# A change to a kernel

A Trainium2 kernel in raw Bass. Each change is traced through the code before it is run; then its result is given, and at the end why.

## The inputs

From the reference program:

~~~python
D_MODEL = 1024
BATCH = 1
SEQ = 256
DEPTH = 2
DEC_BATCH = 8
DEC_SEQ = 8
PAST_LEN = 2048
PAGE_SIZE = 128
GLA_HEADS = 4
GLA_DK = 64
GLA_DV = 128
GLA_RANK = 16
GLA_TAU = 16.0
GLA_CHUNK = 64
SB_HEADS = 4
SB_DIM = 64
SB_BLOCK = 128
SB_BIAS_INIT = -8.0
CONV_CH = 256
CONV_WIDTH = 31
D_FF = 2816
EPS = 1e-6
GLA_QK = GLA_HEADS * GLA_DK
GLA_V = GLA_HEADS * GLA_DV
SB_W = SB_HEADS * SB_DIM
MIX_WIDTH = GLA_V + SB_W + CONV_CH
IN_SIZES = (GLA_QK, GLA_QK, GLA_V, GLA_V, GLA_RANK, SB_W, SB_W, SB_W, 2 * CONV_CH)
IN_COLS = sum(IN_SIZES)
kernel_name = "hymba_gla_stickbreak_conformer_macaron_step"
_drawn_inputs = setup_inputs
def setup_inputs(seed: int = 0) -> dict:
    key = jax.random.key(seed)
    keys = jax.random.split(key, 32)
    f32 = jnp.float32
    nrm = lambda i, shape, scale: jax.random.normal(keys[i], shape, f32) * scale
    gain = lambda i, shape: 1.0 + 0.02 * jax.random.normal(keys[i], shape, f32)
    n_pages = PAST_LEN // PAGE_SIZE
    n_used = DEC_BATCH * n_pages
    n_pool = n_used + (n_used + 3) // 4
    page_table = jax.random.permutation(keys[4], n_pool)[:n_used].reshape(DEC_BATCH, n_pages).astype(jnp.int32)
    L, D, F = DEPTH, D_MODEL, D_FF
    return {
        'x_prompt': nrm(0, (BATCH, SEQ, D), 1.0),
        'x_sample': nrm(1, (DEC_BATCH, DEC_SEQ, D), 1.0),
        'cache_sb_k': nrm(2, (L, n_pool, PAGE_SIZE, SB_HEADS, SB_DIM), 1.0),
        'cache_sb_v': nrm(3, (L, n_pool, PAGE_SIZE, SB_HEADS, SB_DIM), 1.0),
        'page_table': page_table,
        'state_gla': nrm(5, (L, DEC_BATCH, GLA_HEADS, GLA_DK, GLA_DV), 1.0),
        'state_conv': nrm(6, (L, DEC_BATCH, CONV_WIDTH - 1, CONV_CH), 0.5),
        'ffn1_norm_pre': gain(7, (L, D)),
        'ffn1_norm_post': gain(8, (L, D)),
        'ffn1_w_gate': nrm(9, (L, D, F), D ** -0.5),
        'ffn1_w_up': nrm(10, (L, D, F), D ** -0.5),
        'ffn1_w_down': nrm(11, (L, F, D), F ** -0.5),
        'mix_norm_pre': gain(12, (L, D)),
        'mix_norm_post': gain(13, (L, D)),
        'w_in': nrm(14, (L, D, IN_COLS), D ** -0.5),
        'gla_w_a2': nrm(15, (L, GLA_RANK, GLA_QK), GLA_RANK ** -0.5),
        'gla_b_a': nrm(16, (L, GLA_QK), 0.1),
        'gla_norm': gain(17, (L, GLA_V)),
        'sb_bias': SB_BIAS_INIT + nrm(28, (L, SB_HEADS), 0.1),
        'conv_w': nrm(18, (L, CONV_WIDTH, CONV_CH), CONV_WIDTH ** -0.5),
        'conv_b': nrm(19, (L, CONV_CH), 0.02),
        'conv_norm_g': gain(20, (L, CONV_CH)),
        'conv_norm_b': nrm(21, (L, CONV_CH), 0.02),
        'w_out': nrm(22, (L, MIX_WIDTH, D), MIX_WIDTH ** -0.5),
        'ffn2_norm_pre': gain(23, (L, D)),
        'ffn2_norm_post': gain(24, (L, D)),
        'ffn2_w_gate': nrm(25, (L, D, F), D ** -0.5),
        'ffn2_w_up': nrm(26, (L, D, F), D ** -0.5),
        'ffn2_w_down': nrm(27, (L, F, D), F ** -0.5),
    }
def setup_inputs(seed=0):
    import zlib
    import numpy as np
    out = dict(_drawn_inputs(seed))
    spreads = {}
    factors = {'ffn1_norm_post': 2.881,
     'gla_norm': 14.361,
     'sb_bias': 8.0,
     'conv_norm_g': 16.857,
     'conv_norm_b': 16.859,
     'ffn2_norm_pre': 3.912,
     'ffn2_norm_post': 16.243,
     'mix_norm_post': 3.111}
    for name, (base, spread) in spreads.items():
        noise = np.random.default_rng([zlib.crc32(name.encode()), seed]).standard_normal(out[name].shape)
        drawn = base * np.exp(spread * noise) if base else spread * noise
        out[name] = __import__('jax').numpy.asarray(drawn.astype(out[name].dtype))
    for name, factor in factors.items():
        out[name] = (out[name] * factor).astype(out[name].dtype)
    return out
~~~

## The kernel

This version passes the check below. Parts that the changes do not touch are left out, as marked.

~~~python
from contextlib import ExitStack
import numpy as np
import concourse.bass as bass
from concourse import mybir
ALU = mybir.AluOpType
ACT = mybir.ActivationFunctionType
F32 = mybir.dt.float32
F32R = mybir.dt.float32r
U8 = mybir.dt.uint8
I32 = mybir.dt.int32
P = 128
D = 1024
# ... lines 13 to 65 left out
        n += a.shape[1]
        parts.append(full)
    put("ident", np.eye(P))
    put("mean_d", np.full((P, P), 1.0 / D))
    put("mean_dv", np.full((P, P), 1.0 / DV))
    put("mean_ch", np.full((P, P), 1.0 / 256))
    put("ones", np.ones((P, P)))
    put("from_here", (i[:, None] >= i[None, :]).astype(np.float32))
    seg = np.ones(T)
    seg[[0, P]] = 0
    seg[TP::DT] = 0
    put("gla_keep", np.tile(seg, (P, 1)))
    put("causal", np.where(i[:, None] < i[None, :], 0, NEG))
    b, t = i[:TS] // DT, i[:TS] % DT
    qbatch, qhead, qt_ = i // 32, i // DT % H, i % DT
    mask = [np.where((b[None, :] == G * g + qbatch[:, None]) & (t[None, :] < qt_[:, None]), 0, NEG) for g in range(DB // G)]
    put("new_mask", np.concatenate(mask, 1))
    put("head_of", (qhead[:, None] == np.arange(H)[None, :]).astype(np.float32))
    put("batch_of", (b[:, None] == np.arange(DB)[None, :]).astype(np.float32))
    put("eps", np.full((P, 1), EPS))
    level = np.zeros((P, 8, P), np.uint8)
    level[:, 0] = np.eye(P)
    for n_, w in enumerate(LEVELS):
        s, q = i[:, None], i[None, :]
        level[:, n_ + 1] = (s // (2 * w) == q // (2 * w)) & (s % (2 * w) < w) & (q % (2 * w) >= w)
    return np.concatenate(parts, 1), at, level.reshape(P, 8 * P)
CONST, AT, LEVEL = constants()
SEMAPHORES = """
wa2_cleared const_loaded x_loaded0 x_loaded1 x_stored x_turned x_placed pre_loaded pre_turned pre_placed par_loaded row_loaded state_loaded state_out st_out conv_out
w_loaded0 w_loaded1 w_loaded2 w_loaded3 w_loaded4 w_loaded5 w_loaded6 w_loaded7 w_hi w_lo w_used act_step dve_step par_turned par_placed
par_ready sq_ready sx_done x_mean f7_ready gate_r gt_ready r_ready h_hi h_lo v_turned v_placed x_ready gate_act gate_up gu_hi gu_lo f_ready
fsq_ready ss_done post_mean zin_act zin_dve glu_ready cleared cst_turned cst_placed rs_placed sk_turned sk_placed
cso_turned cso_placed loga_pre loga_x loga_neg loga_l b_ready qk_d qk_e qk_ready qk_used att_done rect_done gates_ready khat_d khat_e khat_ready
knat_turned knat_ready knm_ready s1_prod st_prod s1_ready s2_ready st_done o_prod o_sq o_mean o_r o_read o_done
conv_packed conv_y conv_mean conv_d conv_v conv_var conv_r conv_n conv_done
bq_ready qb_ready pz_prod pz_neg pz_l pz_sp pz_cum pz_lw pz_w po_done
zn_prod zn_neg zn_l zn_lw wn_ready wn_turned wn_placed
kn_loaded0 kn_loaded1 kx_turned kx_stored0 kx_stored1 kz_loaded ks_loaded0 ks_loaded1 kp_loaded0 kp_loaded1 vs_loaded0 vs_loaded1 vp_loaded0 vp_loaded1 kt_turned kt_copied kt_used
z_placed z_l lw_ready w_ready wt_turned wt_placed v_used po_prod oq_placed oq_turned so_done mix_hi mix_lo yf_turned yf_placed y7_placed yx_turned y_mean y_r y_placed
"""
def keys_loaded(l, it, parity):
    return 64 * (max(TURNED[l] - 1, 0) + sum(TURNED[l] <= i <= it and i % 2 == parity for i in range(ITS)))
def scored(l, it):
    return 2 * min(it + 1, TURNED[l]) + max(it + 1 - TURNED[l], 0)
def unit_of(l, it, b):
    return sum(ITS - n for n in TURNED[:l]) * G + (it - TURNED[l]) * G + b
def per_layer(l):
    n = dict(state_loaded=64, state_out=80, st_out=32, conv_out=48, cst_turned=1, cst_placed=4, rs_placed=2, cleared=9, zin_act=6,
             zin_dve=NIN - 6, glu_ready=2, loga_pre=1, loga_x=2, loga_neg=1, loga_l=1, b_ready=2, qk_d=7, qk_e=7, qk_ready=7, qk_used=12,
             att_done=20, rect_done=6, gates_ready=1, khat_d=2, khat_e=4, khat_ready=2, knat_turned=1, knat_ready=2, knm_ready=1,
             s1_prod=1, s1_ready=1, s2_ready=2, st_prod=4, st_done=16, o_prod=4, o_sq=4, o_mean=4, o_r=4, o_read=4, o_done=4, conv_packed=2,
             conv_y=1, conv_mean=1, conv_d=2, conv_v=2, conv_var=1, conv_r=1, conv_n=2, conv_done=2, bq_ready=1, qb_ready=4, pz_prod=1,
             pz_neg=3, pz_l=3, pz_sp=3, pz_cum=1, pz_lw=3, pz_w=3, po_prod=1, po_done=1, zn_prod=1, zn_neg=1, zn_l=1, zn_lw=1,
             wn_ready=1, wn_turned=1, wn_placed=1, sk_turned=1, sk_placed=2, cso_turned=1, cso_placed=2, v_turned=6, v_placed=18,
             kz_loaded=256 if TURNED[l] else 0, kp_loaded0=256 + 64 * max(TURNED[l] - 1, 0), kp_loaded1=256 + 64 * max(TURNED[l] - 1, 0),
             ks_loaded0=256 + keys_loaded(l, ITS, 0), ks_loaded1=256 + keys_loaded(l, ITS, 1),
             vs_loaded0=256, vs_loaded1=256, vp_loaded0=256, vp_loaded1=256,
             kt_turned=8 * TURNED[l], kt_copied=8 * TURNED[l], kt_used=scored(l, ITS - 1), z_placed=ITS, z_l=ITS, lw_ready=ITS, w_ready=ITS, wt_turned=ITS,
             wt_placed=ITS, v_used=2 * ITS, oq_placed=2, oq_turned=2, so_done=8, mix_hi=8, mix_lo=8)
    return n
def level_parts(n_):
    return n_ + 1 + min(n_ + 1, 4)
def level_copies(n_):
    return 2 * (min(n_ + 1, 6) + min(n_ + 1, 4))
def zin_done(at, m):
    if m < 13:
        return at("zin_dve", m + 1)
    return at("zin_act", m - 12) if m < 19 else at("zin_dve", m - 5)
def slots():
    slot = []
    for l in range(L):
        other = 4 * (l % 2)
        attn = 4 - other
        slot += [(u + other) % SLOTS for u in range(U_FFN)]
        slot += [attn + m if m < 4 else other + (m - 4) % 4 for m in range(NIN)]
        slot += [other + (n + 3) % 4 if n < 4 else attn + n - 4 for n in range(KD)]
        slot += [(u + other) % SLOTS for u in range(U_FFN)]
    return slot
SLOT = slots()
TURN = [SLOT[:u].count(SLOT[u]) for u in range(len(SLOT))]
# ... lines 146 to 156 stand in the diff
SCORE_BANK = (4, 2)
MEAN_BANK = (3, 5, 0, 1)
class Steps:
    def __init__(self, eng, own):
        self.eng, self.own, self.count, self.last = eng, own, {}, None
    def __call__(self, ins, sem=None):
        sem = self.own if sem is None else sem
        ins.then_inc(sem, 1)
        self.count[sem.name] = self.count.get(sem.name, 0) + 1
        self.last = (sem, self.count[sem.name])
        return ins
    def settle(self):
        self.eng.wait_ge(*self.last)
def splits(u):
    return u + 1 - sum(u >= l * U_END + U_IN + M_LR for l in range(L))
def tiles_of(u):
    v = u % U_END
    v = v - U_FFN2 if v >= U_FFN2 else v
    return DOWN[(v - 2 * FT) % 3][1] if 2 * FT <= v < U_FFN else KD
def build(nc, ins, outs):
    stack = ExitStack()
    top = [nc.sbuf_base + 31 & ~31]
    def sb(name, shape, dt=F32, at=None):
        size = int(np.prod(shape[1:])) * (1 if dt == U8 else 4)
        size = size + 31 & ~31
        where = top[0] if at is None else at[0]
        if at is None:
            top[0] += size
        else:
            at[0] += size
        return nc.alloc_sbuf_tensor_at(name, shape, dt, offset=where)
    const = sb("const", [P, CONST.shape[1]])
    level = sb("level", [P, 8, P], U8)
    xT = sb("xT", [P, KD, T])
    raw_at = top[0]
    raw = sb("raw", [P, SLOTS, 8, P])
    w_l = sb("w_l", [P, SLOTS, 8, P], F32R, at=[raw_at])
    w_at = top[0]
    w_h = sb("w_h", [P, SLOTS, 8, P], F32R)
    h_at = top[0]
    hh = sb("hh", [P, KD, T], F32R)
    hl = sb("hl", [P, KD, T], F32R)
    h_end = top[0]
    fT = sb("fT", [P, KD, T])
    sq_at = top[0]
    sq = sb("sq", [P, 2, T])
    ss_at = top[0]
    ss = sb("ss", [P, T])
    sx = sb("sx", [P, T])
    rs = sb("rs", [P, T])
    rln = sb("rln", [P, T])
    rsT = sb("rsT", [P, NT])
    ht_at = top[0]
    ht = sb("ht", [P, 2, T])
    par_all = sb("par_all", [P, L, NPAR])
    sbb_all = sb("sbb_all", [P, L, H])
    wa2_all = sb("wa2_all", [P, L, 256])
    pages = sb("pages", [1, DB * PAGES], I32)
    base = top[0]
    a = [base]
    guh = sb("guh", [P, FT, T], F32R, a)
    gul_at = a[0]
    gul = sb("gul", [P, FT, T], F32R, a)
    gul_end = a[0]
    sg = sb("sg", [P, 2, T], at=a)
    gt = sb("gt", [P, 2, T], at=a)
    gr = sb("gr", [P, 2, T], at=a)
    end_ffn = a[0]
    a = [base]
    qs = sb("qs", [P, 2, T], at=a)
    ks = sb("ks", [P, 2, T], at=a)
    svn = sb("svn", [P, NT, 256], at=a)
    ext = sb("ext", [P, 2, EXT], at=a)
    qb = sb("qb", [P, 2, DB * 32], at=a)
    bq = sb("bq", [P, 1], at=a)
    cso_p = sb("cso_p", [P, 256], at=[a[0]])
    zn = sb("zn", [P, DB // G, TS], at=a)
    tn = sb("tn", [P, DB // G, TS], at=a)
    sn = sb("sn", [P, DB // G, TS], at=a)
    wTn = sb("wTn", [P, DB // G, P], at=a)
# ... lines 237 to 297 left out
    sm = {name: stack.enter_context(nc.semaphore(name)) for name in SEMAPHORES.split()}
# ... lines 299 to 308 left out
    def all_stored(eng, l):
        if TURNED[l] < ITS:
            for half in range(2):
                eng.wait_ge(sm[f"kx_stored{half}"], 64 * (unit_of(l, ITS - 1, G - 1) + 1) // 2)
    def score_bank(l, it):
        return bank[4 if it < TURNED[l] else SCORE_BANK[it % 2]]
# ... lines 315 to 321 left out
    with nc.Block() as block:
        @block.sync
        def _(sp_):
# ... lines 325 to 331 left out
            def load(u, w, l, k0, c):
                slot, n = SLOT[u], tiles_of(u)
                if BEFORE[u] is not None:
                    sp_.wait_ge(sm["w_used"], BEFORE[u] + 1)
# ... lines 336 to 348 left out
            for l in range(L):
# ... lines 350 to 353 left out
                def load_in(m):
# ... lines 355 to 358 left out
                    sp_.wait_ge(sm["w_used"], BEFORE[u] + 1)
                    sp_.dma_start(raw[:, SLOT[u], 0, :].rearrange("p (k r) -> p k r", r=16), ins["w_in"][l, :, c:c + 16].rearrange("(k p) r -> p k r", p=P)).then_inc(w_loaded[SLOT[u]], 16)
                def keys(h):
                    if h % 2 == 0:
                        page_ids(sp_, ids, h // 2, (0, 1))
                    for b in (0, 1):
                        if h < 4:
                            sp_.wait_ge(sm["w_used"], U + U_IN + 4)
# ... lines 367 to 370 left out
                def keys_staged(it):
                    if it < 2:
                        sp_.wait_ge(sm["w_used"], U + U_IN + 4)
                    elif it < TURNED[l] + 2:
                        sp_.wait_ge(*at("kt_turned" if it % 2 == 0 else "kt_used", (8 if it % 2 == 0 else 2) * TURNED[l]))
# ... lines 376 to 381 left out
                def values(it):
                    page_ids(sp_, ids, it, (0, 1))
                    for half in range(2):
                        for b in (0, 1):
                            if it < 2 and TURNED[l] < ITS:
# ... lines 387 to 398 left out
                if TURNED[l]:
# ... lines 400 to 403 left out
                    keys_staged(1)
                load_in(8)
                load_in(9)
                for m in range(7, 20):
                    load_in(m + 3)
                    for h in range(4, 2 * TURNED[l]):
                        if SLOT_OF[h - 2] == m:
                            keys(h)
                    for it in range(max(TURNED[l], 2), ITS):
                        if m == (SCORED[l][it - 2] if it - 2 >= TURNED[l] else SLOT_OF[2 * TURNED[l] - 1] + it % 2):
                            keys_staged(it)
                for it in range(ITS):
                    values(it)
                    for n in {0: (0,), 1: (1, 2), 3: (3,)}.get(it, ()):
                        load(U + U_OUT + n, ins["w_out"], l, 0, n * P)
                sp_.wait_ge(*at("v_used", 2 * ITS - 2))
                for n in range(4, KD):
                    load(U + U_OUT + n, ins["w_out"], l, 0, n * P)
                ffn(U + U_FFN2, l, ins["ffn2_w_gate"], ins["ffn2_w_up"], ins["ffn2_w_down"])
            for g in range(2):
                c = slice(g * 512, (g + 1) * 512)
                for n in range(2):
                    sp_.wait_ge(sm["y_placed"], 3 * g + n + 1)
                    sp_.dma_start(outs["y_prompt"][0, n * P:(n + 1) * P, c], yt[:, n, c]).then_inc(sm["x_stored"], 16)
                sp_.wait_ge(sm["y_placed"], 3 * g + 3)
                sp_.dma_start(outs["y_sample"].rearrange("b t d -> (b t) d")[:, c], yt[TS:P, 2, c]).then_inc(sm["x_stored"], 16)
            sp_.wait_ge(sm["x_stored"], 96)
        @block.gpsimd
        def _(pool):
            pool.memset(wa2_all[:, :, :], 0.0).then_inc(sm["wa2_cleared"], 1)
            pool.wait_ge(sm["wa2_cleared"], 1)
            for l in range(L):
                for g in range(4):
                    pool.dma_start(wa2_all[32 * g:32 * g + 16, l, :], ins["gla_w_a2"][l]).then_inc(sm["row_loaded"], 16)
                pool.dma_start(sbb_all[:, l, :], ins["sb_bias"][l:l + 1].to_broadcast([P, H])).then_inc(sm["row_loaded"], 16)
            so = sm["state_out"]
            ids = [pool.alloc_register(f"pool_page{i}") for i in range(4 * G)]
            for l in range(L):
                U = l * U_END
                def at(name, n):
                    return sm[name], (per[name] if l else 0) + n
                def keys(h):
                    if h % 2 == 0:
                        page_ids(pool, ids, h // 2, (2, 3))
                    for i, b in enumerate((2, 3)):
                        if h < 4:
                            pool.wait_ge(sm["w_used"], U + U_IN + 4)
                        else:
                            pool.wait_ge(*at("kt_turned", 4 * (h - 2) + b + 1))
                        for j in range(2):
                            pool.dma_start(heads(kpg[l][:, h % 2, b, j, :]), page(pool, ids[4 * i + 2 * (h % 2) + j], ins["cache_sb_k"], l)).then_inc(sm[f"kp_loaded{h % 2}"], 16)
                def values(it):
                    page_ids(pool, ids, it, (2, 3))
                    for half in range(2):
                        for b in (2, 3):
                            if it < 2 and TURNED[l] < ITS:
                                pool.wait_ge(*at("kt_used", scored(l, ITS - 2 + it)))
                            elif it == 0:
                                pool.wait_ge(*at("kt_turned", 57 + 2 * b + half))
                            elif it == 1:
                                pool.wait_ge(*at("kt_used", 16))
                            else:
                                pool.wait_ge(*at("v_used", 2 * it - 3 + half))
                            for n in (2 * half, 2 * half + 1):
                                pool.dma_start(heads(vpg[l][it % 2][:, b, n, :]), page(pool, ids[4 * (b - 2) + n], ins["cache_sb_v"], l)).then_inc(sm[f"{'vp' if half else 'kp'}_loaded{it % 2}"], 16)
                def load_rows(g):
                    i = g - unit_of(l, TURNED[l], 0)
                    if g >= 2:
                        pool.wait_ge(sm["kx_turned"], g - 1)
                    page_ids(pool, ids, TURNED[l] + i // G, (i % G,))
                    for n in range(4):
                        pool.dma_start(kn_[32 * n:32 * n + 32, g % 2], quarter(pool, ids[n], ins["cache_sb_k"], l)).then_inc(sm[f"kn_loaded{g % 2}"], 16)
                def store_turned(g):
                    i = g - unit_of(l, TURNED[l], 0)
                    pool.wait_ge(sm["kx_turned"], g + 1)
                    for n in range(4):
                        pool.dma_start(turned_keys[l, TURNED[l] + i // G, i % G, :, :, n, :].rearrange("(r p) a s -> p a r s", p=32),
                                       kx_[32 * n:32 * n + 32, g % 2].rearrange("p (a r) s -> p a r s", a=2)).then_inc(sm[f"kx_stored{g % 2}"], 16)
                if l:
                    pool.wait_ge(sm["v_used"], l * per["v_used"])
# ... lines 484 to 490 stand in the diff
                    load_rows(g)
                for g in range(first, stop):
                    store_turned(g)
                    if g + 2 < stop:
                        load_rows(g + 2)
                all_stored(pool, l)
                if TURNED[l]:
                    page_ids(pool, ids, 0, range(G))
                    for h in range(2):
                        for b in range(G):
                            for j in range(2):
                                pool.dma_start(heads(kpz[:, h, b, j, :]), page(pool, ids[4 * b + 2 * h + j], ins["cache_sb_k"], l)).then_inc(sm["kz_loaded"], 16)
                pool.wait_ge(sm["w_used"], U + U_IN)
                for p_ in range(2):
                    pool.dma_start(st[:, :, p_, :], ins["state_gla"][l, :, 2 * p_:2 * p_ + 2].rearrange("b h k v -> (h k) b v")).then_inc(sm["state_loaded"], 16)
                for g in range(2):
                    pool.dma_start(cst[0:4 * HALO, g, :], ins["state_conv"][l, 4 * g:4 * g + 4].rearrange("b k c -> (b k) c")).then_inc(sm["state_loaded"], 16)
                pool.memset(ext[:, 0, 0:HALO], 0.0).then_inc(sm["cleared"], 1)
                pool.wait_ge(*at("cleared", 1))
                pool.memset(ext[:, 1, 0:HALO], 0.0).then_inc(sm["cleared"], 1)
                pool.wait_ge(*at("cleared", 2))
                pool.memset(qb[:, :, :], 0.0).then_inc(sm["cleared"], 1)
                pool.wait_ge(*at("cleared", 3))
                pool.memset(att[:, :, :, :], 0.0).then_inc(sm["cleared"], 1)
                pool.wait_ge(*at("cleared", 4))
                pool.memset(qt[:, :, :, :], 0.0).then_inc(sm["cleared"], 1)
                pool.wait_ge(*at("cleared", 5))
                pool.memset(kt[:, :, :, :], 0.0).then_inc(sm["cleared"], 1)
                pool.wait_ge(*at("cleared", 6))
                pool.memset(wTn[:, :, :], 0.0).then_inc(sm["cleared"], 1)
                pool.wait_ge(*at("cleared", 7))
                pool.memset(gv[TS:P, 2, :], 0.0).then_inc(sm["cleared"], 1)
                pool.wait_ge(*at("cleared", 8))
                pool.memset(svn[TS:P, 2, :], 0.0).then_inc(sm["cleared"], 1)
                def store_rows(name, t):
                    pool.dma_start(outs["prompt_sb_" + name][l, 0].rearrange("(n p) h d -> p n (h d)", p=P), t[:, 0:2, :]).then_inc(so, 16)
                    pool.dma_start(outs["sample_sb_" + name][l].rearrange("b t h d -> (b t) (h d)"), t[0:TS, 2, :]).then_inc(so, 16)
                for h in range(2, 2 * ITS):
                    if h < 2 * TURNED[l]:
                        keys(h)
                    if h == 8:
                        pool.wait_ge(*at("sk_placed", 2))
                        store_rows("k", skn)
                    if h == 10:
                        pool.wait_ge(*at("cso_placed", 2))
                        pool.dma_start(outs["prompt_conv_state"][l, 0], cso_p[0:HALO, :]).then_inc(sm["conv_out"], 16)
                        for g in range(2):
                            pool.dma_start(outs["sample_conv_state"][l, 4 * g:4 * g + 4].rearrange("b k c -> (b k) c"), cso[0:4 * HALO, g, :]).then_inc(sm["conv_out"], 16)
                    if h == 13:
                        pool.wait_ge(*at("v_placed", 6))
                        store_rows("v", svn)
                for it in range(ITS):
                    values(it)
                pool.wait_ge(*at("s2_ready", 2))
                pool.dma_start(outs["prompt_gla_state"][l, 0].rearrange("(p h) k v -> (h k) p v", p=2), s2[:, :, :]).then_inc(so, 16)
                pool.wait_ge(*at("st_done", 16))
                for p_ in range(2):
                    pool.dma_start(outs["sample_gla_state"][l, :, 2 * p_:2 * p_ + 2].rearrange("b h k v -> (h k) b v"), st[:, :, p_, :]).then_inc(sm["st_out"], 16)
            pool.wait_ge(sm["conv_out"], 48 * L)
            pool.wait_ge(so, 80 * L)
            pool.wait_ge(sm["st_out"], 32 * L)
        @block.tensor
        def _(pe):
            for j in range(KD):
                if j % 4 == 0:
                    pe.wait_ge(sm[f"x_loaded{j // 4}"], 48 if j == 0 else 32)
                if j >= 4:
                    pe.wait_ge(sm["x_placed"], j - 3)
                for n in range(NT):
                    rows = P if n < 2 else TS
                    ins_ = pe.transpose(bank[j % 4][:, n * P:n * P + rows], xn[0:rows, n, j * P:(j + 1) * P],
                                        cst_("ident", rows, rows))
                ins_.then_inc(sm["x_turned"], 1)
                if j == 1:
                    pe.wait_ge(sm["pre_loaded"], 16)
                    pe.transpose(bank[7][:, 256:264], parn[0:8, 0, :], cst_("ident", 8, 8)).then_inc(sm["pre_turned"], 1)
            def unit(u, out, rhs_h, rhs_l, k0=0, tiles=KD, part=None):
                slot, n = SLOT[u], tiles_of(u)
                pe.wait_ge(sm["w_lo"], u + 1)
                for k in part or range(n):
# ... lines 571 to 574 left out
                if k == n - 1:
                    last.then_inc(sm["w_used"], 1)
            def first_entry(banks):
                for q, b_ in enumerate(banks):
# ... lines 579 to 595 left out
                    last.then_inc(sm["w_used"], 1)
            def entry(u0, M, banks):
                for k in range(KD):
# ... lines 599 to 606 left out
                    for q, b_ in enumerate(banks):
                        last = pe.matmul(b_[:, 0:T], w_h[:, SLOT[u0 + q], k, :], hl[:, k, :], start=False, stop=(k == KD - 1))
                        if k == KD - 1:
                            last.then_inc(sm["w_used"], 1)
# ... lines 611 to 666 left out
            def ffn(k2, M, U0):
                g0 = FT * k2
# ... lines 669 to 672 left out
                for i in range(1, FT // 2):
                    for t in range(2):
                        if i >= 2:
                            pe.wait_ge(sm["gate_r"], g0 + 2 * (i - 2) + t + 1)
                        if k2 % 2 and i == t == 1:
                            pe.wait_ge(sm["st_done"], 16 * (k2 // 2) + 16)
                        if k2 % 2 and i == 1 and t == 0:
                            pe.wait_ge(sm["st_done"], 16 * (k2 // 2) + 8)
                        unit(U0 + 4 * i + 2 * t, ffn_bank(i, 2 * t)[:, 0:T], hh, hl)
                        if i == 1 and t == 0:
# ... lines 683 to 685 left out
                            if k2 % 2:
                                pe.wait_ge(sm["st_done"], 16 * (k2 // 2) + 12)
# ... lines 688 to 693 left out
                if k2 == 2 * L - 1:
# ... lines 695 to 729 left out
            for l in range(L):
# ... lines 731 to 826 left out
                def scores_staged(it):
# ... lines 828 to 831 left out
                    if it - 2 >= TURNED[l]:
                        pe.wait_ge(*at("z_placed", it - 1))
                    elif TURNED[l] and it % 2 == 0:
                        pe.wait_ge(*at("z_placed", it))
                    elif TURNED[l]:
                        pe.wait_ge(*at("kt_copied", 8 * TURNED[l]))
# ... lines 838 to 910 left out
                def values(it):
                    pe.wait_ge(*at("wt_placed", it + 1))
                    for j in range(4):
                        if j % 2 == 0:
                            if j == 0:
                                pe.wait_ge(*at(f"ks_loaded{it % 2}", keys_loaded(l, ITS, it % 2) + 64 * (it // 2 + 1)))
                                pe.wait_ge(*at(f"kp_loaded{it % 2}", 64 * max(TURNED[l] - 1, 0) + 64 * (it // 2 + 1)))
# ... lines 918 to 925 left out
                def gate_rows(u, out, part):
# ... lines 927 to 931 left out
                    if k == KD - 1:
                        last.then_inc(sm["w_used"], 1)
                entry(U + U_IN, M1, [in_bank(m) for m in range(4)])
                for m in range(4, NIN):
# ... lines 936 to 945 left out
                    hs = TURNS[l].get(m, (2 * ITS,))
                    h, last_h = hs[0], hs[-1]
                    if h < 2 * TURNED[l]:
                        turn_keys(h, (0, 1))
                    if m in TURNS[l] and 0 < h <= 2 * TURNED[l]:
                        scores(h - 1)
                    if m in SCORES_AT[l]:
                        scores_staged(SCORES_AT[l][m])
# ... lines 954 to 972 left out
                    if last_h < 2 * TURNED[l]:
# ... lines 974 to 1022 left out
                def out_part(first, stop, units=range(4)):
                    for i in range(first, stop):
                        k = MIX_ORDER[i]
                        pe.wait_ge(*at("mix_lo", i + 1))
                        for n in units:
# ... lines 1028 to 1033 left out
                            if i == KD - 1:
                                last.then_inc(sm["w_used"], 1)
# ... lines 1036 to 1040 left out
                if TURNED[l]:
                    pe.wait_ge(*at("kt_copied", 8 * TURNED[l]))
# ... lines 1043 to 1135 left out
        def _(act):
# ... lines 1137 to 1153 left out
            def evac_f(N, n, u, b_):
                act.wait_ge(sm["w_used"], u + 1)
# ... lines 1156 to 1207 left out
            def ffn(k2, M, U0):
                g0 = FT * k2
# ... lines 1210 to 1213 left out
                if k2 % 2:
                    act.wait_ge(sm["state_out"], (k2 + 1) // 2 * per["state_out"])
                    act.wait_ge(sm["conv_out"], (k2 + 1) // 2 * per["conv_out"])
# ... lines 1217 to 1229 left out
                for n in range(KD):
# ... lines 1231 to 1233 left out
                    evac_f(M, n, Ud + 3 * n + 2, bank[n % 4 if k2 < 2 * L - 1 else n % 2])
                if k2 < 2 * L - 1:
                    post_norm(M)
            exp_ln()
            for l in range(L):
# ... lines 1239 to 1316 left out
                for m in range(7, NIN):
                    what = UNITS_IN[m][0]
                    for h in TURNS[l].get(m, (None,)):
                        turning = h is not None and h < 2 * TURNED[l]
                        it = SCORES_AT[l].get(m) if h is None or h % 2 or h < 2 else h // 2 - 1
# ... lines 1322 to 1327 left out
                        if h is None or h == TURNS[l][m][0]:
# ... lines 1329 to 1344 left out
                    for it in WEIGHTS_AT[l].get(m, ()):
# ... lines 1346 to 1386 left out
                    if what in ("gv", "sv"):
                        act.wait_ge(sm["w_used"], U + U_IN + m + 1)
                        A(nsa(fT[:, 4 + (m + 1) % 2, :], in_bank(m)[:, 0:T], ACT.Copy), sm["zin_act"])
                act.wait_ge(*at("knat_turned", 1))
                act.wait_ge(sm["w_used"], U + U_IN + NIN)
# ... lines 1392 to 1467 left out
        def _(dve):
# ... lines 1469 to 1507 left out
                    dve.wait_ge(*done)
                    V(dve.tensor_tensor(xT[:, j, :], xT[:, j, :], ht[:, j % 2, :], ALU.add), sm["x_ready"])
                g0 = par_all[:, N // 3, 24 + 8 * (N % 3):25 + 8 * (N % 3)]
                dve.wait_ge(sm["f_ready"], 7 * N + 7)
                for half, c in enumerate((slice(0, T // 2), slice(T // 2, T))):
                    dve.wait_ge(sm["r_ready"], 3 * N + 2 + half)
                    V(dve.scalar_tensor_tensor(ht[:, 0, c], fT[:, 0, c], g0, rs[:, c], ALU.mult, ALU.mult))
                    V.settle()
                    V(dve.tensor_tensor(xT[:, 0, c], xT[:, 0, c], ht[:, 0, c], ALU.add), sm["x_ready"])
                add(1, term(1))
                for j in range(2, KD):
                    dve.wait_ge(sm["x_ready"], 9 * N + j)
                    done = term(j)
                    if more:
                        h_lo(N + 1, j - 2)
                    add(j, done)
                if more:
                    h_lo(N + 1, KD - 2)
                    h_lo(N + 1, KD - 1)
            def new_states(l, pairs):
                for pair in pairs:
                    dve.wait_ge(sm["st_prod"], l * per["st_prod"] + STATE_ORDER.index(pair) + 1)
                    for b in (2 * pair, 2 * pair + 1):
                        for p_ in range(2):
                            c0 = (b % 2) * 256 + p_ * DV
                            V(dve.scalar_tensor_tensor(st[:, b, p_, :], st[:, b, p_, :], aend[:, p_, 2 + b:3 + b], bank[S_BANK[pair]][:, c0:c0 + DV], ALU.mult, ALU.add), sm["st_done"])
            def settle_in(M, u0):
                if M % 3 == 2:
                    new_states(M // 3, (1,))
                    lo(u0 + 4)
                    new_states(M // 3, (3,))
                    lo(u0 + 5)
                    new_states(M // 3, (2,))
                    sum_squares(M)
                    lo(u0 + 6)
                    lo(u0 + 7)
                else:
                    sum_squares(M)
                    for q in range(5, 8):
                        lo(u0 + q)
                dve.wait_ge(sm["r_ready"], 3 * M + 1)
            staged = [0]
            def stage_keys(k2, units):
                stop = (unit_of(0, ITS, 0), unit_of(0, ITS, 0) + 16, unit_of(1, ITS, 0), 0)[k2]
                for _ in range(units):
                    g = staged[0]
                    if g >= stop:
                        return
                    dve.wait_ge(sm[f"kn_loaded{g % 2}"], 64 * (g // 2 + 1))
                    if g >= 2:
                        dve.wait_ge(sm[f"kx_stored{g % 2}"], 64 * (g // 2))
                    V(dve.transpose(kx_[:, g % 2].rearrange("p c (j s) -> p j c s", s=32), kn_[:, g % 2].rearrange("p j (c d) -> p j c d", d=32)), sm["kx_turned"])
                    staged[0] += 1
            def ffn(k2, M, U0):
                g0 = FT * k2
                settle_in(M, U0)
                if k2 % 2:
                    dve.wait_ge(sm["state_out"], (k2 + 1) // 2 * per["state_out"])
                    dve.wait_ge(sm["conv_out"], (k2 + 1) // 2 * per["conv_out"])
                for i in range(FT // 2):
                    for t in range(2):
                        nxt = [U0 + 4 * i + 2 * t + m + LEAD for m in range(2)]
                        dve.wait_ge(sm["w_used"], U0 + 4 * i + 2 * t + 1)
                        if i:
                            dve.wait_ge(sm["gate_act"], g0 + 2 * i + t - 1)
                        V(dve.tensor_tensor(gr[:, t, :], ffn_bank(i, 2 * t)[:, 0:T], rs[:, :], ALU.mult), sm["gate_r"])
                        if i == 0:
                            nxt = [U0 + 8, U0 + 9]
                        if i or t == 0:
                            lo(nxt[0])
                        dve.wait_ge(sm["w_used"], U0 + 4 * i + 2 * t + 2)
                        dve.wait_ge(sm["gate_act"], g0 + 2 * i + t + 1)
                        if i:
                            dve.wait_ge(sm["gu_lo"], g0 + 2 * i + t - 1)
                        V(dve.tensor_tensor(gt[:, t, :], sg[:, t, :], ffn_bank(i, 2 * t + 1)[:, 0:T], ALU.mult), sm["gate_up"])
                        V.settle()
                        V(dve.tensor_tensor(gt[:, t, :], gt[:, t, :], rs[:, :], ALU.mult), sm["gt_ready"])
                        if i or t == 0:
                            lo(nxt[1])
                        dve.wait_ge(sm["gu_hi"], g0 + 2 * i + t + 1)
# ... lines 1588 to 1594 stand in the diff
                    for m in range(3):
                        if 3 * n + m + LEAD < 3 * KD + 5:
                            lo(Ud + 3 * n + m + LEAD)
                    if n < KD - 2:
                        stage_keys(k2, 1)
                    if 0 < n < KD - 1:
                        add_square(M, n)
                    if k2 == 2 * L - 1 and n in (2, 4, 6):
                        a_, b_ = (bank[4], bank[5]) if n == 4 else (bank[2], bank[3])
                        dve.wait_ge(sm["yf_turned"], n // 2)
                        V(dve.tensor_copy(yt[:, 0:2, (n - 2) * P:n * P], a_[:, :].rearrange("p (t c) -> p t c", t=2)), sm["yf_placed"])
                        V(dve.tensor_copy(yt[TS:P, 2, (n - 2) * P:n * P], b_[TS:P, 0:2 * P]), sm["yf_placed"])
                    if k2 == 2 * L - 1 and n == 7:
                        dve.wait_ge(sm["yf_turned"], 4)
                        V(dve.tensor_copy(yt[:, 0:2, 6 * P:7 * P], bank[4][:, 0:2 * P].rearrange("p (t c) -> p t c", t=2)), sm["yf_placed"])
                        V(dve.tensor_copy(yt[TS:P, 2, 6 * P:7 * P], bank[4][TS:P, 2 * P:3 * P]), sm["yf_placed"])
                if k2 < 2 * L - 1:
                    post_norm(M, bank[3])
            def place_x(j):
                dve.wait_ge(sm["x_turned"], j + 1)
                V(dve.tensor_copy(xT[:, j, :], bank[j % 4][:, 0:T]), sm["x_placed"])
            place_x(0)
            place_x(1)
            dve.wait_ge(sm["pre_turned"], 1)
            V(dve.tensor_copy(par_all[:, 0, 0:8], bank[7][:, 256:264]), sm["pre_placed"])
            dve.wait_ge(sm["pre_placed"], 1)
            place_x(2)
            place_x(3)
            h_lo(0, 0)
            place_x(4)
            h_lo(0, 1)
            lo(0)
            place_x(5)
            h_lo(0, 2)
            place_x(6)
            h_lo(0, 3)
            place_x(7)
            for j in range(4, KD):
                h_lo(0, j)
            lo(1)
            lo(2)
            dve.wait_ge(sm["par_turned"], 1)
            turned = bank[7][:, 0:L * P].rearrange("p (l c) -> p l c", l=L)
            V(dve.tensor_copy(par_all[:, 0, 8:], turned[:, 0, 8:NPAR]), sm["par_placed"])
            V(dve.tensor_copy(par_all[:, 1, :], turned[:, 1, 0:NPAR]), sm["par_placed"])
            dve.wait_ge(sm["par_placed"], 2)
            for c in (24, 40):
                V(dve.tensor_scalar(par_all[:, :, c:c + 8], par_all[:, :, c:c + 8], 0.5, None, ALU.mult), sm["par_ready"] if c == 40 else None)
            lo(3)
            lo(4)
            for l in range(L):
                U = l * U_END
                M1 = 3 * l + 1
                sbb = sbb_all[:, l, :]
                def at(name, n):
                    return sm[name], (per[name] if l else 0) + n
                def par(name, c):
                    return par_all[:, l, PAR[name] + c:PAR[name] + c + 1]
                ffn(2 * l, 3 * l, U)
                settle_in(M1, U + U_IN)
                tapped = {}
                def conv(k):
                    if k == 0:
                        V.settle()
                    for c in range(2):
                        v = ext[:, c, HALO + TP:].rearrange("p (b t) -> p b t", b=DB)[:, :, k:k + DT]
                        for n, (out, x) in enumerate(((yT[:, c, 0:TP], ext[:, c, k:k + TP]),
                                       (yT[:, c, TP:T].rearrange("p (b t) -> p b t", b=DB), v))):
                            if k == 0:
                                V(dve.tensor_scalar(out, x, par("conv_w", c), par("conv_b", c), ALU.mult, ALU.add))
                            else:
                                dve.wait_ge(*tapped[c, n])
                                V(dve.scalar_tensor_tensor(out, x, par("conv_w", 2 * k + c), out, ALU.mult, ALU.add),
                                  sm["conv_y"] if k == TAPS - 1 and c == n == 1 else None)
                            tapped[c, n] = V.last
                def blocks(t, w, half=None):
                    if w <= 4:
                        v = t.rearrange("p a (n t) -> p (a n) t", t=2 * w)
                        return v if half is None else v[:, :, half * w:half * w + w]
                    v = t[:, :, 0:TP].rearrange("p a (n t) -> p a n t", t=2 * w)
# ... lines 1675 to 1699 left out
                def scaled_in(m):
                    what, c, _ = UNITS_IN[m]
                    dve.wait_ge(sm["w_used"], U + U_IN + m + 1)
# ... lines 1703 to 1731 left out
                for m in range(7, NIN):
# ... lines 1733 to 1796 left out
                    for h in TURNS[l].get(m, ()):
                        if h >= 2 and h % 2 == 0:
                            log_weights(h // 2 - 1)
                    if m in SCORES_AT[l]:
                        log_weights(SCORES_AT[l][m])
# ... lines 1802 to 1934 left out
~~~

## The check

Each version is built for the chip and then run in the instruction-level simulator with its race detector on. The run must end, and the outputs must be finite and agree with the reference within bounds. A version can fail by a data race, a semaphore race, a deadlock, NaN or inf, wrong values, a read of memory that it has not written, or a refusal by the build. The simulator fills memory that was never written with NaN and refuses most reads of bytes that still belong to an earlier tile.

## Change 1, to the kernel above

~~~diff
--- before.py
+++ after.py
@@ -146,11 +146,10 @@
 BEFORE = [max((v for v in range(u) if SLOT[v] == SLOT[u]), default=None) for u in range(len(SLOT))]
 TAPS_EARLY = {14: 1, 15: 1, 16: 1, 17: 1, 18: 1, 19: 1}
 TAPS_LATE = {9: 2, 10: 2, 11: 2, 12: 1, 13: 1, 14: 2, 16: 2, 18: 2, 19: 1, 20: 3, 21: 2, 22: 2}
-TURNED = (8, 0)
-TURNS = ({7: (0,), 8: (1,), 9: (2,), 10: (3, 4), 11: (5,), 12: (6, 7), 13: (8,), 14: (9,), 15: (10,), 16: (11,), 17: (12,), 18: (13,),
-          19: (14,), 20: (15,), 21: (16,), 22: (17,)}, {})
-SCORES_AT = ({}, {9: 0, 10: 1, 12: 2, 13: 3, 15: 4, 17: 5, 19: 6, 21: 7})
-WEIGHTS_AT = ({14: (2, 3), 16: (1, 4), 18: (0, 5), 20: (6,)}, {14: (2, 3), 16: (1, 4), 18: (0, 5), 20: (6,)})
+TURNED = (4, 0)
+TURNS = ({7: (0,), 8: (1,), 9: (2,), 10: (3,), 11: (4,), 12: (5,), 13: (6,), 14: (7,), 15: (8,)}, {})
+SCORES_AT = ({16: 4, 18: 5, 20: 6, 21: 7}, {9: 0, 10: 1, 12: 2, 13: 3, 15: 4, 17: 5, 19: 6, 21: 7})
+WEIGHTS_AT = ({15: (0,), 16: (1, 2), 18: (3,), 19: (4,), 20: (5,)}, {14: (2, 3), 16: (1, 4), 18: (0, 5), 20: (6,)})
 KEYS_EARLY = ((0,), ())
 SLOT_OF = {h: m for m, hs in TURNS[0].items() for h in hs}
 SCORED = [{it: m for m, it in at.items()} for at in SCORES_AT]
@@ -484,7 +483,7 @@
                     pool.wait_ge(so, 80 * l)
                     pool.wait_ge(sm["conv_out"], 48 * l)
                 else:
-                    pool.wait_ge(sm["w_used"], 16)
+                    pool.wait_ge(sm["w_used"], 8)
                 pool.wait_ge(sm["const_loaded"], 48)
                 first, stop = unit_of(l, TURNED[l], 0), unit_of(l, ITS, 0)
                 for g in range(first, min(first + 2, stop)):
@@ -1588,7 +1587,7 @@
                         if k2 % 2 and i == 5 and t == 0:
                             dve.wait_ge(sm["st_out"], (k2 + 1) // 2 * per["st_out"])
                         V(dve.tensor_tensor(gul[:, 2 * i + t, :], gt[:, t, :], guh[:, 2 * i + t, :].bitcast(F32), ALU.subtract), sm["gu_lo"])
-                        if i and t == 0:
+                        if i >= (1 if k2 else 3) and (t == 0 or k2 == 0 and i >= 8):
                             stage_keys(k2, 1)
                 Ud = U0 + 2 * FT
                 for n in range(KD):
~~~

### Trace

1. The hunks, in order.
 - Tables: `TURNED` goes from (8, 0) to (4, 0). Layer 0's `TURNS` ends at h=8, `SCORES_AT` gains its 4 to 7 at m=16, 18, 20, 21, and `WEIGHTS_AT` is reordered. This touches kpz, kpg, kn_, kx_, turned_keys, banks 4 and 2, and kt_*, ks_*, kp_*, kn_*, kx_*.
 - Pool, layer 0: `w_used` 16 becomes 8 before the first load.
 - DVE `ffn`: `stage_keys` runs under `i >= (1 if k2 else 3) and (t == 0 or k2 == 0 and i >= 8)`.

2. Unit counts. `unit_of(0, 8, 0)` was 0 and is now (8-4)*4 = 16. `unit_of(1, 8, 0)` = 16+32 = 48. So `stop` in `stage_keys` is (16, 32, 48, 0).
 FT = 22, so i runs 0..10.
 - k2=0: i=3..10 at t=0 gives 8, and i=8, 9, 10 at t=1 gives 3. With n=0..5 that makes 17 offers for 16 units.
 - k2=1 and k2=2: 10+6 = 16 offers each, reaching 32 and 48.
 - k2=3 returns at once because 48 >= 0.
 `and` binds before `or`, so later FFNs keep the old condition. All units get staged.

3. Pool against DVE in layer 0. `first, stop` = 0, 16.
 - First trip: loads 0 and 1 are issued, and DVE waits `kn_loaded0` 64. Four DMAs of 16 give 64.
 - Middle, g=8: the load waits `kx_turned` 7, so unit 6 has left that half of kn_. DVE waits kn_loaded0 320 and kx_stored0 256, which are five loads and four stores.
 - Last, g=15: the load waits kx_turned 14, the store waits 16.
 - Layer 1 starts at g=16: DVE waits kn_loaded0 576 and kx_stored0 512. Layer 0 left 512 in each.
 - `all_stored(pool, 0)` waits 64*16//2 = 512 per half, exactly what is stored.
 Load g+2 is issued only after unit g is turned, and store g only after its turn, so no later increment can fill an earlier threshold. The Trainium skill's DMA page says that only the full 16 per transfer means landed; these thresholds are full counts.

4. Can DVE stall for ever at its first staging? That is at i=3, t=0, after `dve.wait_ge(sm["w_used"], U0 + 4 * i + 2 * t + 2)`, which is 14. Pool needs only 8, plus `const_loaded` 48, which nothing printed ties to staging. No cycle.

5. Does the earlier start (8) let kn_ or kx_ overwrite start-up data such as xn or parn? Their addresses are left out. The last xn read is signalled by `x_turned`, and DVE waits for 8 in `place_x(7)` before `lo(1)`. It waits `par_turned` before `lo(3)`. `unit` waits `w_lo` u+1 before it multiplies, so w_used 8 lies behind both. Layer 1 already stages during k2=1 and k2=2, beside the same FFN buffers. Closed as far as the printed lines reach.

6. Turned keys, layer 0. SP issues `keys(h)` for h=4..7 at m = SLOT_OF[h-2] = 9, 10, 11, 12; Pool runs h=2..7. Per parity that is three h values of 64, so 192, which is 64*max(TURNED-1, 0). PE turns h=0 early, by `KEYS_EARLY`, turns h=1..7 at m=8..14 and scores h-1 at m=8..15, the last being `scores(7)` at m=15 from entry h=8. kt_turned ends at 32 and kt_used at 8. Single-element tuples make hs[0] = hs[-1], a case the old table also held.

7. Staged keys, layer 0. `range(max(TURNED[l], 2), ITS)` gives it=4..7.
 - it=4: m = 14+0, waits kt_turned 32.
 - it=5: m = 14+1, waits kt_used 8.
 - it=6 and 7: m = SCORED[0][4] = 16 and SCORED[0][5] = 18; their wait is left out.
 All lie in 7..19, so all are issued. Turning of h=7 is in PE's m=14 and `scores(7)` in m=15. By then SP has issued units up to m+3, so PE's unit m is not behind the wait. The ACT and DVE split lead in this loop is left out, so a longer cycle cannot be fully excluded. Layer 1 has the same form, with SP at SCORED[it-2] waiting beside PE's score of it-2.

8. Score banks. it=3 sits in bank 4. it=4 also uses bank 4 and takes `pe.wait_ge(*at("z_placed", it))` = 4, so the four turned results are out. it=5 uses bank 2 and waits kt_copied 32. it=6 waits z_placed 5, it=7 waits 6. Each wait names the previous user of that score bank. ACT derives its it as `h // 2 - 1` for h=2, 4, 6, 8 (0..3), then 4..7 from SCORES_AT. DVE's `log_weights` gives the same eight. z_placed reaches 8 = ITS.

9. Values. it=0 and 1 now take `if it < 2 and TURNED[l] < ITS`, with scored(0, 6) = 8+3 = 11 and scored(0, 7) = 12. The old branch's threshold 57, which kt_turned could no longer reach, is not taken. PE's thresholds: ks_loaded keys part 64*(3+2) = 320, then 64 per value load; kp_loaded keys part 192. Issued per parity: ks 192+128+256 = 576 and kp 192+256 = 448, equal to `per_layer(0)`. Layer 1's offsets, if `per` is per_layer(0) as its use implies, stay exact.

10. Does a staged read see turned_keys before it is stored? The helper `all_stored` waits 512 per half, and Pool meets that before its layer-0 kpz loads. Ordering SP's staged read after Pool's stores needs their completion, and the helper's count is that completion's. SP's own wait is unseen.

11. `WEIGHTS_AT[0]` lists 0, 1, 2, 3, 4, 5 where the old one lists 2, 3, 1, 4, 0, 5, 6. Iteration 6 is no longer listed, and 7 never was. `w_ready` must still reach 8, and the rest must come from ACT code that is left out. A generic remainder takes 6 and 7; a fixed 7 would hang PE at `wt_placed`. In time the entries are legal: log weights 0..5 are made at m=9, 11, 13, 15, 16, 18 and used at m=15, 16, 16, 18, 19, 20, never earlier. Whether a w buffer for it=0 is free at m=15 rather than 18 depends on unseen addresses. The old order was not ascending, so its consumer cannot rely on a plain it+1 count. Open, with no printed line against it.

12. Operands and space. No new instruction form appears: the same DVE transpose and the same DMAs with l=0. kpg and vpg are indexed by layer and were used at l=0 before; turned_keys[0] has a layer index. No printed allocation grows.

13. Weighing. Every printed count, threshold and bank wait works out for four turned and four staged iterations, including branches that only a mixed value makes meaningful, such as `SLOT_OF[2 * TURNED[l] - 1] + it % 2`. The riskiest new access is the layer-0 staging of kn_ and kx_ in the first FFN, closed by the w_used chain in step 5 and by `all_stored`. The main remaining doubt is the tail that must take weight iteration 6, a hang if it is fixed; after it, a buffer race from the earlier weights. A pass is the forecast.

Verdict before the run: it passes the check (chance of passing: 71 in 100).

### Result

The version deadlocked.

~~~text
DeadlockException: Deadlock detected!
simulate(): machine quiescent with 7 timeline(s) still parked — deadlock:
  Core 0: PE waits for ACT, ACT waits for PE.
  Core 0: PE is stuck at I-9059 (EventSemaphore, just before kernel.py:902): w_ready (Sem238) is 7 and must be >= 8. ACT I-17633 (Activation, kernel.py:1310) would add 1, but comes 487 instructions after I-16800, where ACT is stuck; 7 more instructions would add to it.
  Core 0: ACT is stuck at I-16800 (Activation, kernel.py:1313): wt_turned (Sem239) is 7 and must be >= 8. PE I-9063 (Matmult, kernel.py:902) would add 1, but comes 4 instructions after I-9059, where PE is stuck; 8 more instructions would add to it.
  Core 0: SP is stuck at I-1052 (DMACopy, kernel.py:335): w_used (Sem126) is 91 and must be >= 93. PE I-9144 (Matmult, kernel.py:1032) would add 1, but comes 75 instructions after I-9059, where PE is stuck; 242 more instructions would add to it.
  Core 0: DVE is stuck at I-19357 (EventSemaphore, just before kernel.py:1812): v_used (Sem241) is 14 and must be >= 16. PE I-9087 (Matmult, kernel.py:921) would add 1, but comes 25 instructions after I-9059, where PE is stuck; 17 more instructions would add to it.
  Core 0: PL is stuck at I-3641 (DMACopy, kernel.py:547): st_done (Sem185) is 4 and must be >= 16. DVE I-19457 (TensorScalarPtr, kernel.py:1532) would add 1, but comes 56 instructions after I-19357, where DVE is stuck; 27 more instructions would add to it.
~~~

## Trying a fix

Step 11 names it: `WEIGHTS_AT[0]` dropped iteration 6. ACT's six listed weights and likely one fixed tail weight leave `w_ready` at 7, so PE misses 8 and ACT `wt_turned` 8. List 6 at m=21, one unit after its scores, as layer 1 does.

~~~diff
--- before.py
+++ after.py
@@ -150,5 +150,5 @@
 TURNS = ({7: (0,), 8: (1,), 9: (2,), 10: (3,), 11: (4,), 12: (5,), 13: (6,), 14: (7,), 15: (8,)}, {})
 SCORES_AT = ({16: 4, 18: 5, 20: 6, 21: 7}, {9: 0, 10: 1, 12: 2, 13: 3, 15: 4, 17: 5, 19: 6, 21: 7})
-WEIGHTS_AT = ({15: (0,), 16: (1, 2), 18: (3,), 19: (4,), 20: (5,)}, {14: (2, 3), 16: (1, 4), 18: (0, 5), 20: (6,)})
+WEIGHTS_AT = ({15: (0,), 16: (1, 2), 18: (3,), 19: (4,), 20: (5,), 21: (6,)}, {14: (2, 3), 16: (1, 4), 18: (0, 5), 20: (6,)})
 KEYS_EARLY = ((0,), ())
 SLOT_OF = {h: m for m, hs in TURNS[0].items() for h in hs}
~~~

Iterations 0 to 6 are then listed once each, so with the tail `w_ready` reaches 8 in layer 0 and later layer offsets stay exact. DVE makes log weight 6 at m=20, before ACT asks for it at m=21, and ACT's score work for iteration 7 precedes the weights in that unit. The left-out buffers, and layer 1, which the deadlock hid, remain the risk; neither has a printed line against it. Chance of passing: 82 in 100.

The patched version passed the check.

The run confirms that listing iteration 6 ends the deadlock, and that layer 1 then completes within the check; the patched version was not run on a chip. The patch cures the fault and gives up no part of the change. One tail weight per layer is still a reading of left-out lines, as the try's "likely" says; the result fits it.

## Why change 1 failed

The deciding rule is that a wait needs as many increments as it counts; it comes from the code and the message. In the passing kernel both rows of `WEIGHTS_AT` listed iterations 0 to 6, which protected these waits. A chip would be harmed: the Trainium skill's page on debugging hangs lists unsatisfiable semaphore waits as a cause of a hang (not run).

The trace in hindsight. Step 11 reached the right place and left it open: "A generic remainder takes 6 and 7; a fixed 7 would hang PE at `wt_placed`." The generic reading was given the benefit without support. Both rows of the passing kernel list exactly 0 to 6, and `w_ready=ITS` is 8 per layer, so that kernel made one weight elsewhere in each layer. This did not prove the tail fixed, but it made a hang the stronger reading. PE is in fact parked earlier, on `w_ready`, not `wt_placed`.

The same step's remark that the consumer "cannot rely on a plain it+1 count" was untested. `pe.wait_ge(*at("wt_placed", it + 1))` is such a count, and the message's `w_ready` threshold of 8, waited for while `wt_turned` stands at 7, fits another.

Step 13's "Every printed count, threshold and bank wait works out" was too wide: the printed `w_ready=ITS` had no shown producer for iteration 6. The step named that tail as its main doubt and still forecast a pass. Its second doubt, a buffer race from earlier weights, concerns entries that the patched version keeps; that version passed. The staging, key and score-bank counts of steps 2, 3, 6, 8 and 9 recount correctly, if step 6's `kt_used` of 8 is read as the share of the turned iterations; by `scored(0, 7)` the layer ends at 12.

To carry over. When a schedule table is rewritten, count its entries against the old row and against the semaphore total they must supply. An iteration missing from the new row needs a producer shown elsewhere before the step is closed.
